# A change to a kernel

A Trainium2 kernel in raw Bass. Each change is traced through the code before it is run; then its result is given, and at the end why.

## The inputs

From the reference program:

~~~python
D_MODEL = 1024
BATCH = 1
SEQ = 512
DEPTH = 1
DEC_BATCH = 8
DEC_SEQ = 4
PAST_LEN = 4096
PAGE_SIZE = 128
D_CONV = D_MODEL
CONV_WIDTH = 31
CONV_BUF = CONV_WIDTH - 1
M_HEADS = 4
D_M = 2 * D_MODEL
DV = D_M // M_HEADS
DK = DV // 2
D_QK = M_HEADS * DK
D_FF = 4 * D_MODEL
CHUNK = 128
EPS = 1e-6
FGATE_BIAS_INIT = 3.0
IN_SIZES = (D_CONV, D_CONV, D_QK, D_QK, D_M, D_M, M_HEADS, M_HEADS, D_MODEL, D_MODEL)
D_IN = sum(IN_SIZES)
kernel_name = "conformer_mlstm_gated_hybrid_step"
_drawn_inputs = setup_inputs
def setup_inputs(seed: int = 0) -> dict:
    key = jax.random.key(seed)
    ks = jax.random.split(key, 32)
    nrm = jax.random.normal
    f32 = jnp.float32
    x_prompt = nrm(ks[0], (BATCH, SEQ, D_MODEL), f32)
    x_sample = nrm(ks[1], (DEC_BATCH, DEC_SEQ, D_MODEL), f32)
    state_conv = nrm(ks[2], (DEPTH, DEC_BATCH, CONV_BUF, D_CONV), f32)
    state_C = 0.1 * nrm(ks[3], (DEPTH, DEC_BATCH, M_HEADS, DV, DK), f32)
    state_n = 0.5 * nrm(ks[4], (DEPTH, DEC_BATCH, M_HEADS, DK), f32)
    state_m = nrm(ks[5], (DEPTH, DEC_BATCH, M_HEADS), f32)
    def gain(k, n):
        return 1.0 + 0.05 * nrm(k, (DEPTH, n), f32)
    f_start = sum(IN_SIZES[:7])
    b_in = 0.02 * nrm(ks[8], (DEPTH, D_IN), f32)
    b_in = b_in.at[:, f_start:f_start + M_HEADS].add(FGATE_BIAS_INIT)
    return {
        "x_prompt": x_prompt,
        "x_sample": x_sample,
        "state_conv": state_conv,
        "state_C": state_C,
        "state_n": state_n,
        "state_m": state_m,
        "g_pre_mix": gain(ks[6], D_MODEL),
        "w_in": nrm(ks[7], (DEPTH, D_MODEL, D_IN), f32) * D_MODEL ** -0.5,
        "b_in": b_in,
        "w_dw": nrm(ks[9], (DEPTH, CONV_WIDTH, D_CONV), f32) * CONV_WIDTH ** -0.5,
        "b_dw": 0.02 * nrm(ks[10], (DEPTH, D_CONV), f32),
        "g_cln": gain(ks[11], D_CONV),
        "b_cln": 0.02 * nrm(ks[12], (DEPTH, D_CONV), f32),
        "w_conv_out": nrm(ks[13], (DEPTH, D_CONV, D_MODEL), f32) * D_CONV ** -0.5,
        "g_mh": gain(ks[14], D_M),
        "w_m_out": nrm(ks[15], (DEPTH, D_M, D_MODEL), f32) * D_M ** -0.5,
        "w_o": nrm(ks[16], (DEPTH, D_MODEL, D_MODEL), f32) * D_MODEL ** -0.5,
        "g_post_mix": gain(ks[17], D_MODEL),
        "g_pre_ff": gain(ks[18], D_MODEL),
        "w_ff1": nrm(ks[19], (DEPTH, D_MODEL, D_FF), f32) * D_MODEL ** -0.5,
        "b_ff1": 0.02 * nrm(ks[20], (DEPTH, D_FF), f32),
        "w_ff2": nrm(ks[21], (DEPTH, D_FF, D_MODEL), f32) * D_FF ** -0.5,
        "b_ff2": 0.02 * nrm(ks[22], (DEPTH, D_MODEL), f32),
        "g_post_ff": gain(ks[23], D_MODEL),
    }
def setup_inputs(seed=0):
    import zlib
    import numpy as np
    out = dict(_drawn_inputs(seed))
    spreads = {}
    factors = {'b_cln': 5.042, 'b_ff1': 4.228, 'b_ff2': 6.01}
    for name, (base, spread) in spreads.items():
        noise = np.random.default_rng([zlib.crc32(name.encode()), seed]).standard_normal(out[name].shape)
        drawn = base * np.exp(spread * noise) if base else spread * noise
        out[name] = __import__('jax').numpy.asarray(drawn.astype(out[name].dtype))
    for name, factor in factors.items():
        out[name] = (out[name] * factor).astype(out[name].dtype)
    return out
~~~

## The kernel

This version passes the check below. Parts that the changes do not touch are left out, as marked.

~~~python
import math
import concourse.bass as bass
from concourse import mybir
from contextlib import ExitStack
P = 128
D_MODEL = 1024
KT = D_MODEL // P
SEQ = 512
DEC_B, DEC_T = 8, 4
NS = DEC_B * DEC_T
TT = SEQ + NS
FRONT = 256
# ... lines 13 to 24 left out
DV, DK = 512, 256
VT, QT = DV // P, DK // P
# ... lines 27 to 31 left out
PERHEAD = 2 * QT + 2 * VT
# ... lines 33 to 49 left out
S_CONV = S_GATE + KT
S_MEM = S_CONV + KT // 2
S_OUT = S_MEM + KT // 2
S_FF = S_OUT + KT // 2
S_HALF = HID // 2 + KT // 2
COLS = {}
_at = 0
for _name, _n in (("b_ug", 8), ("b_ua", 8), ("b_q", 8), ("b_k", 8), ("b_o", 16), ("b_gc", 8), ("b_gm", 8),
                  ("b_dw", 8), ("g_cln", 8), ("b_cln", 8), ("g_pre_mix", 8), ("g_mh", 16), ("g_post_mix", 8),
                  ("g_pre_ff", 8), ("b_ff1", 32), ("b_ff2", 8), ("g_post_ff", 8)):
    COLS[_name] = _at
    _at += _n
N_COLS = _at
R_NEGM, R_M, R_WINTER, R_WK, R_DEC = 0, TT, 2 * TT, 2 * TT + NS, 2 * TT + 2 * NS
N_ROW = R_DEC + DEC_B
PT_AT = [0, 512, 896, 1152]
N_PT = 1280
ORDER = [0, 2, 4, 6, 1, 3, 5, 7]
QUAD = 4
APART = NS + NS // QUAD
# ... lines 70 to 76 stand in the diff
DVE_PER_HEAD = 78
SQUARES_BEHIND = {2: (0, 1, 2), 3: (3, 4, 5), 4: (6, 7)}
class Steps:
    def __init__(self):
        self.n, self.off = 0, 0
    def loop(self, i, per):
        self.start, self.per, self.off = self.n, per, i * per
    def leave(self, turns):
        assert self.n - self.start == self.per, (self.n - self.start, self.per)
        self.n, self.off = self.start + self.per * turns, 0
    def add(self):
        self.n += 1
        return self.off + self.n
def hybrid_layer(nc, xT, wstream, w_gates, cols, b_gates, b_v, w_dw, hist, c_in, n_in, m_in,
                 yT, conv_p, conv_s, c_p, n_p, m_p, c_s, n_s, m_s):
    f32, f32r = mybir.dt.float32, mybir.dt.float32r
    ALU = mybir.AluOpType
    ACT = mybir.ActivationFunctionType
    X = mybir.AxisListType.X
    rows_dram = nc.dram_tensor("head_rows", (HEADS, N_ROW), f32, kind="Internal").ap()
    ctx = ExitStack()
    with ctx:
        cursor = [4224]
        def at(name, shape, dt, where=None):
            size = 4
            for n in shape[1:]:
                size *= n
            size = (size + 31) // 32 * 32
            where_ = cursor[0] if where is None else where
            t = nc.alloc_sbuf_tensor_at(name, shape, dt, offset=where_)
            if where is None:
                cursor[0] += size
            assert max(cursor[0], where_ + size) <= 229344, (name, cursor[0])
            return t
        wraw = at("wraw", [P, 2, KT, P], f32)
        whi = at("whi", [P, RING, KT, P], f32r)
        wlo = at("wlo", [P, RING, KT, P], f32r)
# ... lines 114 to 119 stand in the diff
        own = at("own", [NS, DEC_B], f32)
        nold = at("nold", [P, HEADS, QT, DEC_B], f32)
        nnew = at("nnew", [P, HEADS, QT, DEC_B], f32)
        npn = at("npn", [P, HEADS, QT], f32)
        eps = at("eps", [P, 1], f32)
        tiny = at("tiny", [P, 1], f32)
        ln_share = at("ln_share", [P, 1], f32)
        warm = at("warm", [P, 1], f32)
        acol = at("acol", [P, ST + 1, HEADS], f32)
        wkcol = at("wkcol", [NS, HEADS], f32)
        mcol = at("mcol", [P, HEADS], f32)
        sel = at("sel", [P, NS], f32)
        asmp = at("asmp", [P, KT, NS], f32, cursor[0])
        rst = at("rst", [P, TT], f32)
        xa0 = cursor[0]
        ahi = at("ahi", [P, KT, TT], f32r)
        alo = at("alo", [P, KT, TT], f32r)
        mhi = at("mhi", [P, 2 * KT, TT], f32r, xa0)
        hm0 = cursor[0]
        hm = at("hm", [P, 2 * KT, TT], f32)
# ... lines 140 to 147 left out
        packp = at("packp", [P, KT, HIST], f32, hm0 + (2 * KT - 4) * TT * 4 + KT * DEC_B * HIST * 4)
        u0 = cursor[0]
        u = at("u", [P, KT, UCOLS], f32)
        y = at("y", [P, KT, TT], f32, u0)
        kept = at("kept", [P, 3, TT], f32, u0 + KT * TT * 4)
        tmp0 = cursor[0]
        vtok = at("vtok", [P, ST + 1, DV], f32)
        pt = at("pt", [P, N_PT], f32)
        kw = at("kw", [P, ST, DK], f32)
        hs0 = cursor[0]
        hs = at("hs", [P, DV], f32)
        kwh = at("kwh", [NS, DK], f32r, hs0)
        kwl = at("kwl", [NS, DK], f32, hs0 + DK * 4)
        qT = at("qT", [P, QT, TT], f32)
        kT = at("kT", [P, QT, TT], f32)
        hb = at("hb", [P, N_ROW], f32)
        wkp = at("wkp", [P, ST], f32)
        bv = at("bv", [P, DV], f32)
        ksum = at("ksum", [P, DK], f32)
        raw0 = cursor[0] - KT * TT * 4
        ghi = at("ghi", [P, KT, TT], f32r, raw0)
# ... lines 169 to 174 stand in the diff
        qn = at("qn", [P, QT, P], f32)
        pts = at("pts", [NS, P], f32)
        nd = at("nd", [P, QT, DEC_B], f32)
        kr = at("kr", [P, QT, DEC_B], f32)
        glo = at("glo", [P, KT, TT], f32r, cursor[0])
        kws = at("kws", [NS, DK], f32, cursor[0])
        hsq = at("hsq", [P, DV], f32, cursor[0])
        cst = at("cst", [P, VT, DK], f32, cursor[0])
        kst = at("kst", [96, DEC_B, DK], f32r)
        vst = at("vst", [96, DV], f32r)
        sst = at("sst", [P, 8], f32)
        accp = at("accp", [P, 2, SEQ], f32)
        kn = at("kn", [P, QT, NS], f32, cursor[0])
        accs = at("accs", [P, 2, NS], f32)
        crg = at("crg", [P, C_RING, QT, DV], f32)
        rw = tmp0
        row = {}
        for name in ("ig", "fg", "ex", "B", "a", "M", "one"):
            row[name] = at("row_" + name, [HEADS, TT], f32, rw)
            rw += TT * 4
        rout = at("rout", [HEADS, N_ROW], f32, rw)
# ... lines 196 to 213 left out
        side = ctx.enter_context(nc.psum_tensor("side", [P, 4, 512], f32))
# ... lines 215 to 218 left out
        def sem(name):
            return ctx.enter_context(nc.semaphore(name))
        x_in = [sem(f"x_in{s}") for s in range(KT // 2)]
        col_in, const_in, gate_in, hist_in = sem("col_in"), sem("const_in"), sem("gate_in"), sem("hist_in")
        raw_in = [sem(f"raw_in{s}") for s in range(2)]
        hb_in, bv_in, x2_in = sem("hb_in"), sem("bv_in"), sem("x2_in")
        c_loaded = [sem(f"c_loaded{s}") for s in range(C_RING)]
        c_saved = [sem(f"c_saved{s}") for s in range(C_RING)]
        rows_out, conv_saved, cst_saved, small_saved, out_saved = (sem(n) for n in (
            "rows_out", "conv_saved", "cst_saved", "small_saved", "out_saved"))
        hi_done, lo_done, chunk_done = sem("hi_done"), sem("lo_done"), sem("chunk_done")
        ready = [sem(f"ready{s}") for s in range(2)]
        drained = [sem(f"drained{s}") for s in range(2)]
        pool_step, dve_step, ex_ready = sem("pool_step"), sem("dve_step"), sem("ex_ready")
        sq_ready, sq_added, stat_ready = sem("sq_ready"), sem("sq_added"), sem("stat_ready")
        conv_packed, ghi_ready, glo_ready, x_stat = sem("conv_packed"), sem("ghi_ready"), sem("glo_ready"), sem("x_stat")
        one_ready = sem("one_ready")
        sig_done, u_full = sem("sig_done"), sem("u_full")
        ms_ready, root_ready, table_in = sem("ms_ready"), sem("root_ready"), sem("table_in")
        asmp_ready, raw_used, vsum_ready, kts_ready, kws_ready = (sem(n) for n in (
            "asmp_ready", "raw_used", "vsum_ready", "kts_ready", "kws_ready"))
        tile_ready, opnd_hi, opnd_lo = sem("tile_ready"), sem("opnd_hi"), sem("opnd_lo")
        gw_hi, gw_lo, gates_ready, fx_ready, ln_ready, rex_ready, rex_done, rows_ready, rowT_ready, rowT_used = (
            sem(n) for n in ("gw_hi", "gw_lo", "gates_ready", "fx_ready", "ln_ready", "rex_ready", "rex_done",
                             "rows_ready", "rowT_ready", "rowT_used"))
        u_done, head_done = sem("u_done"), sem("head_done")
        kt_ready, kt_used = sem("kt_ready"), sem("kt_used")
        st_ready, w_diag, w_ready, pt_ready = sem("st_ready"), sem("w_diag"), sem("w_ready"), sem("pt_ready")
        expm_ready, wkp_ready, vs_hi, vs_all, kh_ready, ops_ready = (sem(n) for n in (
            "expm_ready", "wkp_ready", "vs_hi", "vs_all", "kh_ready", "ops_ready"))
        den_ready, den_squared, sden_ready, sden_abs = sem("den_ready"), sem("den_squared"), sem("sden_ready"), sem("sden_abs")
# ... lines 250 to 255 stand in the diff
        np_used, nn_ready = sem("np_used"), sem("nn_ready")
        wsum_ready, ksum_ready, d_ready, cc_ready, cst_ready = (sem(n) for n in (
            "wsum_ready", "ksum_ready", "d_ready", "cc_ready", "cst_ready"))
        conv_ready, mean_ready, xc_ready, cn_ready, csg_ready = (sem(n) for n in (
            "conv_ready", "mean_ready", "xc_ready", "cn_ready", "csg_ready"))
        mem_hi, mem_lo, mixed = sem("mem_hi"), sem("mem_lo"), sem("mixed")
        o_front, o_square, o_added, o_stat, ff_front, y_front, kept_front = (sem(n) for n in (
            "o_front", "o_square", "o_added", "o_stat", "ff_front", "y_front", "kept_front"))
        y_normed, x1_ready, hid_scaled, hid_pos = sem("y_normed"), sem("x1_ready"), sem("hid_scaled"), sem("hid_pos")
        hidsq_ready, hid_hi, hid_lo = sem("hidsq_ready"), sem("hid_hi"), sem("hid_lo")
        half_done, y_half, sq_half, half_added = (sem(n) for n in ("half_done", "y_half", "sq_half", "half_added"))
        early_scaled, late_scaled, sum_ready = sem("early_scaled"), sem("late_scaled"), sem("sum_ready")
        late_gain = sem("late_gain")
        out_early, out_added, out_copied = sem("out_early"), sem("out_added"), sem("out_copied")
        block = ctx.enter_context(nc.Block())
        def c(name, j):
            return col[:, bass.ds(COLS[name] + j, 1)]
        def tile(buf, j, lo=0, n=TT):
            return buf[:, bass.ds(j, 1), lo:lo + n]
        def wait_filled(eng, h, name):
# ... lines 276 to 345 left out
        def _(pool):
            pool.memset(eps[:, :], EPS).then_inc(pool_step, 1)
            pool.memset(ones[:, :], 1.0).then_inc(pool_step, 1)
# ... lines 349 to 454 left out
        def _(act):
            def hi(i, per, k):
# ... lines 457 to 459 left out
                act.activation(whi[:, k % RING, :, :], wraw[:, k % 2, :, :], ACT.Copy).then_inc(hi_done, 1)
# ... lines 461 to 473 left out
            def operand(j, n, dst):
                act.wait_ge(tile_ready, n + 1)
                act.activation(tile(dst, j), fr[:, 2 + j % 2:3 + j % 2, :], ACT.Copy).then_inc(opnd_hi, 1)
# ... lines 477 to 480 left out
            for q in range(KT // 2):
                act.wait_ge(x_in[q], 16)
                for j in (2 * q, 2 * q + 1):
                    act.activation(tile(ghi, j), tile(x0, j), ACT.Copy, scale=c("g_pre_mix", j)).then_inc(ghi_ready, 1)
# ... lines 485 to 503 left out
            act.activation(wghi[:, :, :], wg[:, :, :], ACT.Copy).then_inc(gw_hi, 1)
# ... lines 505 to 531 left out
                                       bias=c("b_ug", j)).then_inc(drained[0], 1)
                    for step in after.get(k, ()):
                        step()
                act.wait_ge(drained[1], 2 * i + 2)
                act.wait_ge(chunk_done, 4 * i + 4)
            for k in range(4):
                hi(1, 4, k + 3)
                if k % 2 == 0:
                    gated(2 + k // 2)
                if k == 1:
                    gate_exp()
                    gate_log()
            act.wait_ge(u_full, 4)
            glu(2, {1: (gate_weights,)})
            glu(3)
            act.wait_ge(rowT_ready, 1)
            for s in range(ST + 1):
                n = P if s < ST else NS
                act.activation(acol[0:n, s, :], side[0:n, 3, 4 * s:4 * s + 4], ACT.Copy).then_inc(rowT_used, 1)
            act.activation(wkcol[:, :], side[0:NS, 3, 20:24], ACT.Copy).then_inc(rowT_used, 1)
            for j in range(QUAD):
                act.activation(mcol[NS * j:NS * (j + 1), :], side[0:NS, 3, 24:28], ACT.Exp, scale=-1.0).then_inc(rowT_used, 1)
            act.wait_ge(const_in, 32)
            act.wait_ge(pool_step, 24)
            with act.Fori(0, HEADS) as h:
                def use(name):
                    return wait_filled(act, h, name)
                def was_drained(name):
                    wait_drained(act, h, name)
                def split(k):
                    hi(h, PERHEAD, C_HEAD + k)
                def split_value(k):
                    act.wait_ge(raw_used, 2 * h + (k // 2 + 1))
                    act.wait_ge(chunk_done, PERHEAD * h + (C_HEAD + 4 + k - RING + 1))
                    act.activation(whi[:, k, :, :], wraw[:, k % 2, :, :], ACT.Copy).then_inc(hi_done, 1)
                split(3)
                act.wait_ge(hb_in, 16 * h + 16)
                act.activation(hb[:, R_M:R_M + SEQ], hb[:, R_M:R_M + SEQ], ACT.Exp, bias=ln_share[:, :], scale=-2.0).then_inc(expm_ready, 1)
                act.wait_ge(rowT_used, ST + 6)
                act.activation(wkp[:, :], acol[:, 0:ST, bass.ds(h, 1)].rearrange("p s a -> p (s a)"), ACT.Exp,
                               bias=hb[:, R_NEGM + SEQ - 1:R_NEGM + SEQ]).then_inc(wkp_ready, 1)
                for s in range(ST - 1):
                    act.activation(pt[:, PT_AT[s] + P:PT_AT[s] + SEQ - P * s], hb[:, R_NEGM + P * (s + 1):R_NEGM + SEQ],
                                   ACT.Exp, bias=acol[:, s, bass.ds(h, 1)]).then_inc(w_ready, 1)
                split_value(0)
                split_value(1)
                s = use("k0")
                act.activation(kT[:, 0:1, :], slot(s), ACT.Identity, bias=c("b_k", 2 * h)).then_inc(drained[s], 1)
# ... lines 580 to 592 left out
                act.activation(kws[:, :], side[0:NS, 3, 0:DK], ACT.Copy, scale=wkcol[:, bass.ds(h, 1)]).then_inc(kws_ready, 1)
                act.wait_ge(kws_ready, h + 1)
                act.activation(kwh[:, :], kws[:, :], ACT.Copy).then_inc(kh_ready, 1)
                act.wait_ge(wkp_ready, h + 1)
                for half in range(2):
                    act.wait_ge(kt_ready, 2 * h + (half + 1))
                    for q in (2 * half, 2 * half + 1):
                        act.activation(kw[:, q, :], side[:, half, DK * (q % 2):DK * (q % 2 + 1)], ACT.Copy,
# ... lines 601 to 604 left out
                for q in range(3):
                    part = kwl[:, :] if q == 2 else kwh[:, :].bitcast(f32)
                    for n, b in enumerate(ORDER):
                        act.activation(kst[NS * q:NS * (q + 1), n, :], part, ACT.Copy, scale=own[:, b:b + 1]).then_inc(kst_ready, 1)
# ... lines 609 to 611 left out
                act.activation(vst[0:NS, :], vtok[0:NS, ST, :], ACT.Copy).then_inc(vs_hi, 1)
                act.activation(vst[64:96, :], vtok[0:NS, ST, :], ACT.Copy).then_inc(vs_all, 1)
                act.wait_ge(den_ready, h + 1)
                act.activation(sqacc[:, :], side[:, 0, :], ACT.Square, scale=SHARE ** 0.5).then_inc(den_squared, 1)
                act.activation(warm[:, :], eps[:, :], ACT.Sigmoid).then_inc(table_in, 1)
                split(10)
                for k in range(VT):
# ... lines 619 to 624 left out
                    if k == 1:
                        act.wait_ge(sden_ready, h + 1)
                        act.activation(sst[:, 0:1], side[:, 2, 0:1], ACT.Abs).then_inc(sden_abs, 1)
                        act.activation(npn[:, bass.ds(h, 1), :], side[:, 2:3, P:P + QT], ACT.Copy).then_inc(np_used, 1)
                act.preload_act_table_set("natural_log_exp_and_others")
                def weighted_square(k):
                    s = use(f"pv{k}")
                    if k >= 2:
                        act.wait_ge(hsum_ready, VT * h + (k - 1))
                    act.activation(sqh[:, k % 2, :], psum[s][:, 0, :], ACT.Square).then_inc(hsq_ready, 1)
                def state_out(half):
                    act.wait_ge(cc_ready, 2 * h + (half + 1))
                    act.activation(cst[:, 2 * half:2 * half + 2, :].rearrange("p a k -> p (a k)"), side[:, half, :],
                                   ACT.Copy).then_inc(cst_ready, 1)
                weighted_square(0)
                act.wait_ge(snum_ready, h + 1)
                act.wait_ge(srec_ready, h + 1)
                apart(act)
                act.activation(hs[:, :], side[:, 3, :], ACT.Copy, scale=sst[:, 1:2]).then_inc(hs_ready, 1)
                act.wait_ge(hs_ready, h + 1)
                act.activation(hsq[:, :], hs[:, :], ACT.Square, accum_out=sst[:, 2:3]).then_inc(hs_sq, 1)
                act.wait_ge(hs_sq, h + 1)
                act.activation(sst[:, 3:4], sst[:, 2:3], ACT.Ln, bias=eps[:, :], scale=1.0 / DV).then_inc(hs_var, 1)
                act.wait_ge(hs_var, h + 1)
                act.activation(sst[:, 4:5], sst[:, 3:4], ACT.Exp, scale=-0.5).then_inc(hs_std, 1)
                act.wait_ge(hs_std, h + 1)
                act.activation(hs[:, :], hs[:, :], ACT.Copy, scale=sst[:, 4:5]).then_inc(hs_norm, 1)
                weighted_square(1)
# ... lines 653 to 658 stand in the diff
                act.wait_ge(var_ready, h + 1)
                act.activation(sqacc[:, :], sqacc[:, :], ACT.Exp, scale=-0.5).then_inc(std_ready, 1)
                act.wait_ge(conv_saved, 16 * 2)
                act.wait_ge(conv_sum, 2 * h + 2)
                apart(act)
                for q in range(2):
                    act.activation(tile(u, 2 * h + q, 0, SEQ), accp[:, q:q + 1, :], ACT.Copy).then_inc(conv_copied, 1)
                    act.activation(tile(u, 2 * h + q, SEQ, NS), accs[:, q:q + 1, :], ACT.Identity, bias=c("b_dw", 2 * h + q)).then_inc(conv_copied, 1)
            act.wait_ge(head_done, HEADS)
            act.wait_ge(cst_saved, 16 * HEADS)
            for s in range(C_RING):
                act.wait_ge(c_saved[s], 16 * (DEC_B // C_RING) * HEADS)
            for j in range(KT):
                hi(0, 4, C_GATE + j + 3)
                act.wait_ge(chunk_done, C_GATE + j + 1)
                act.activation(tile(sgm, j), slot(j % 2), ACT.Sigmoid, bias=c("b_gm", j)).then_inc(drained[j % 2], 1)
                for m in SQUARES_BEHIND.get(j, ()):
                    act.wait_ge(xc_ready, m + 1)
                    squares(m + KT, tile(u, m), m % 4, 4)
                if j == 5:
                    root(2, stat_ready, 1)
            with act.Fori(0, KT // 4) as i:
                for k in range(4):
# ... lines 682 to 688 left out
                    act.activation(tile(bhi, j), tile(u, j), ACT.Copy).then_inc(opnd_hi, 1)
                    act.wait_ge(chunk_done, 4 * i + (C_GATE + KT + k + 1))
                    act.activation(tile(yc, j), slot(k % 2), ACT.Sigmoid, bias=c("b_gc", j)).then_inc(drained[k % 2], 1)
            with act.Fori(0, KT // 4) as i:
                for k in range(4):
# ... lines 694 to 697 left out
                    for q in range(2):
                        act.activation(tile(mhi, 8 * i + 2 * k + q), tile(hm, 8 * i + 2 * k + q), ACT.Copy).then_inc(mem_hi, 1)
            with act.Fori(0, KT // 2) as i:
                for k in range(4):
                    hi(i, 4, C_MEM + k + 3)
                    if k % 2 == 1:
# ... lines 704 to 706 left out
                        act.activation(tile(bhi, j), tile(yc, j), ACT.Copy).then_inc(opnd_hi, 1)
            for j in range(KT - 2):
# ... lines 709 to 711 left out
                act.activation(tile(y, j), slot(j % 2), ACT.Copy, scale=c("g_post_mix", j)).then_inc(drained[j % 2], 1)
# ... lines 713 to 716 left out
            def o_copied(s, g, done):
                act.activation(y[:, KT - 2 + s, slice(*PARTS[g])], piece(psum[s], g), ACT.Copy,
# ... lines 719 to 725 left out
            def operand_hi(g, j):
                part = slice(*PARTS[g])
                act.wait_ge(x1_ready, KT * g + j + 1)
                act.activation(ahi[:, j, part], yc[:, j, part], ACT.Copy, scale=c("g_pre_ff", j)).then_inc(opnd_hi, 1)
            def keep(k, g):
                act.activation(kept[:, k, slice(*PARTS[g])], piece(psum[k] if k < 2 else side[:, 2:4, :], g),
                               ACT.Copy).then_inc(drained[k % 2] if g == 1 else kept_front, 1)
# ... lines 733 to 771 left out
            def hidden(n, j, bias, b):
# ... lines 773 to 776 left out
                act.activation(tile(hidhi, j), fr[:, 2 + b:3 + b, :], ACT.Copy).then_inc(hid_hi, 1)
# ... lines 778 to 817 left out
            def late_gained(j):
                act.activation(y[:, j, EARLY:TT], y[:, j, EARLY:TT], ACT.Copy, scale=c("g_post_ff", j)).then_inc(late_gain, 1)
# ... lines 820 to 831 left out
            for n in range(ADDED):
                act.wait_ge(sum_ready, n + 1)
                act.activation(y[:, n, EARLY:TT], sum_bank(n), ACT.Copy).then_inc(out_copied, 1)
# ... lines 835 to 837 left out
        def _(dve):
# ... lines 839 to 843 left out
            def lo(i, per, k):
                dve.wait_ge(hi_done, per * i + (k + 1))
                V.tensor_tensor(wlo[:, k % RING, :, :], wraw[:, k % 2, :, :], whi[:, k % RING, :, :].bitcast(f32),
                                ALU.subtract).then_inc(lo_done, 1)
# ... lines 848 to 858 left out
            def operand_pair(j):
# ... lines 860 to 862 left out
                V.tensor_tensor(tile(alo, j), fr[:, 2 + j % 2:3 + j % 2, :], tile(ahi, j).bitcast(f32),
                                ALU.subtract).then_inc(opnd_lo, 1)
            def gained_lo(j):
                dve.wait_ge(ghi_ready, j + 1)
                V.scalar_tensor_tensor(tile(glo, j), tile(x0, j), c("g_pre_mix", j), tile(ghi, j).bitcast(f32), ALU.mult,
                                       ALU.subtract).then_inc(glo_ready, 1)
# ... lines 869 to 908 left out
            V.tensor_tensor(wglo[:, :, :], wg[:, :, :], wghi[:, :, :].bitcast(f32), ALU.subtract).then_inc(gw_lo, 1)
            dve.wait_ge(opnd_hi, 1)
            V.tensor_tensor(tile(alo, 0), fr[:, 2:3, :], tile(ahi, 0).bitcast(f32), ALU.subtract).then_inc(opnd_lo, 1)
# ... lines 912 to 947 left out
            def gate_decay():
                dve.wait_ge(ln_ready, 1)
                lf = mark(V.scalar_tensor_tensor(row["fg"][:, :], row["fg"][:, :], 0.0, row["ex"][:, :], ALU.min, ALU.subtract))
# ... lines 951 to 953 left out
            def gate_max():
                n = mark(V.tensor_tensor(row["a"][:, :], row["ig"][:, :], row["B"][:, :], ALU.subtract))
# ... lines 956 to 962 left out
            def gate_rows():
# ... lines 964 to 966 left out
                V.tensor_tensor(rout[:, R_WINTER:R_WK].rearrange("h (b t) -> h b t", t=DEC_T),
                                m0[:, :].rearrange("h (b a) -> h b a", a=1).broadcast_to([HEADS, DEC_B, DEC_T]), seq("M"),
                                ALU.subtract).then_inc(rex_ready, 1)
                V.tensor_tensor(rout[:, R_WK:R_DEC].rearrange("h (b t) -> h b t", t=DEC_T), seq("a"),
                                seq("M")[:, :, DEC_T - 1:DEC_T].broadcast_to([HEADS, DEC_B, DEC_T]), ALU.subtract).then_inc(rex_ready, 1)
                V.tensor_tensor(rout[:, R_DEC:N_ROW], m0[:, :], last, ALU.subtract).then_inc(rex_ready, 1)
# ... lines 973 to 995 left out
            with dve.Fori(0, HEADS) as h:
# ... lines 997 to 1080 left out
                for s_ in range(ST):
                    s = use(f"v{s_}")
                    V.tensor_tensor(vtok[:, s_, :], psum[s][:, 0, :], bv[:, :], ALU.add).then_inc(drained[s], 1)
                    if s_ == 0:
                        dve.wait_ge(kh_ready, h + 1)
                        V.tensor_tensor(kwl[:, :], kws[:, :], kwh[:, :].bitcast(f32), ALU.subtract).then_inc(kl_ready, 1)
# ... lines 1087 to 1095 left out
                    if s_ == 2:
# ... lines 1097 to 1111 left out
                        w = mark(V.tensor_tensor(sqacc[:, P:SEQ], pt[:, P:SEQ], pt[:, PT_AT[1]:PT_AT[2]], ALU.add))
                        dve.wait_ge(dve_step, w)
                        w = mark(V.tensor_tensor(sqacc[:, 2 * P:SEQ], sqacc[:, 2 * P:SEQ], pt[:, PT_AT[2]:PT_AT[3]], ALU.add))
                        dve.wait_ge(dve_step, w)
                        V.tensor_tensor(sqacc[:, 3 * P:SEQ], sqacc[:, 3 * P:SEQ], pt[:, PT_AT[3]:N_PT], ALU.add).then_inc(wsum_ready, 1)
# ... lines 1117 to 1123 left out
                V.tensor_tensor(vst[NS:2 * NS, :], vtok[0:NS, ST, :], vst[0:NS, :].bitcast(f32), ALU.subtract).then_inc(ops_ready, 1)
                dve.wait_ge(den_squared, h + 1)
                V.scalar_tensor_tensor(sqacc[:, :], hb[:, R_M:R_M + SEQ], CAP, sqacc[:, :], ALU.min, ALU.max).then_inc(d_ready, 1)
# ... lines 1127 to 1131 left out
                for k in range(VT):
# ... lines 1133 to 1135 left out
                        update(1)
                    if k == 1:
                        update(2)
                        update(3)
                    split(11 + k)
                    taps(*O_TAPS[k])
                    if k == 1:
                        dve.wait_ge(sden_abs, h + 1)
                        sd = mark(V.tensor_tensor(sst[:, 0:1], sst[:, 0:1], mcol[:, hh], ALU.max))
                        dve.wait_ge(dve_step, sd)
                        V.reciprocal(sst[:, 1:2], sst[:, 0:1]).then_inc(srec_ready, 1)
                for k in range(VT):
                    s = USES.index(f"pv{k}") % 2
                    dve.wait_ge(hsq_ready, VT * h + (k + 1))
                    d = tile(hm, 4 * h + k, 0, SEQ)
                    if k < VT - 1:
                        V.tensor_tensor(d, d, psum[s][:, 0:1, :], ALU.mult).then_inc(drained[s], 1)
                    if k >= 1:
                        dve.wait_ge(hsum_ready, VT * h + k)
                    else:
                        dve.wait_ge(d_ready, h + 1)
# ... lines 1157 to 1162 stand in the diff
                taps(27, WIDTH - 1)
                taps(WIDTH - 1, WIDTH)
                dve.wait_ge(hst_ready, h + 1)
                for k in range(VT):
                    d = tile(hm, 4 * h + k, SEQ, NS)
                    V.scalar_tensor_tensor(d, side[:, 3:4, NS * k:NS * (k + 1)], c("g_mh", 4 * h + k), d, ALU.mult,
                                           ALU.mult).then_inc(hst_used, 1)
                dve.wait_ge(std_ready, h + 1)
                was_drained("pv3")
                apart(dve)
                for k in range(VT):
                    d = tile(hm, 4 * h + k, 0, SEQ)
                    ins = V.scalar_tensor_tensor(d, d, c("g_mh", 4 * h + k), sqacc[:, :].rearrange("p (a t) -> p a t", a=1), ALU.mult, ALU.mult)
                    if k < VT - 1:
                        mark(ins)
                    else:
                        ins.then_inc(head_done, 1)
                dve.wait_ge(conv_copied, 4 * h + 4)
            st.leave(HEADS)
            dve.wait_ge(head_done, HEADS)
            dve.wait_ge(cst_saved, 16 * HEADS)
# ... lines 1184 to 1200 left out
            def centred(j):
                V.tensor_tensor(tile(u, j, 0, TT), tile(u, j, 0, TT), mu[:, :].rearrange("p (a t) -> p a t", a=1),
                                ALU.subtract).then_inc(xc_ready, 1)
# ... lines 1204 to 1214 left out
            with dve.Fori(0, KT // 4) as i:
                for k in range(4):
# ... lines 1217 to 1222 left out
                    V.tensor_tensor(tile(blo, j), tile(u, j), tile(bhi, j).bitcast(f32), ALU.subtract).then_inc(opnd_lo, 1)
            with dve.Fori(0, KT // 4) as i:
                for k in range(4):
                    lo(i, 4, C_CONV + k + 3)
                    j = 4 * i + k
                    for q in range(2):
                        m = 8 * i + 2 * k + q
                        dve.wait_ge(mem_hi, m + 1)
                        V.tensor_tensor(tile(mlo, m), tile(hm, m), tile(mhi, m).bitcast(f32), ALU.subtract).then_inc(mem_lo, 1)
                    dve.wait_ge(chunk_done, 4 * i + (C_CONV + k + 1))
                    V.tensor_tensor(tile(yc, j), slot(k % 2), tile(yc, j), ALU.mult).then_inc(drained[k % 2], 1)
            with dve.Fori(0, KT // 2) as i:
                for k in range(4):
                    lo(i, 4, C_MEM + k + 3)
                    if k % 2 == 1:
# ... lines 1238 to 1243 left out
                        V.tensor_tensor(tile(blo, j), tile(yc, j), tile(bhi, j).bitcast(f32), ALU.subtract).then_inc(opnd_lo, 1)
# ... lines 1245 to 1269 left out
            def operand_lo(g, j):
                part = slice(*PARTS[g])
                dve.wait_ge(opnd_hi, 3 * KT + KT * g + j + 1)
                V.scalar_tensor_tensor(alo[:, j, part], yc[:, j, part], c("g_pre_ff", j), ahi[:, j, part].bitcast(f32), ALU.mult,
                                       ALU.subtract).then_inc(opnd_lo, 1)
# ... lines 1275 to 1308 left out
            def remainder(n, j, b):
                dve.wait_ge(hid_hi, n + 1)
                V.tensor_tensor(tile(hidlo, j), fr[:, 2 + b:3 + b, :], tile(hidhi, j).bitcast(f32),
                                ALU.subtract).then_inc(hid_lo, 1)
# ... lines 1313 to 1387 left out
        def _(pe):
            def mm(out, lhsT, rhs, start, stop, check=False):
                return pe.matmul(out, lhsT, rhs, start=start, stop=stop, skip_group_check=check)
            def part(s, w, xhi, xlo, kt, first=True, last=True, x_at=0):
                for n, (a, b) in enumerate(((whi, xhi), (whi, xlo), (wlo, xhi))):
                    for g in range(2):
                        ins = mm(piece(psum[s] if s < 2 else side[:, 2:4, :], g), a[:, w, kt, :], b[:, x_at + kt, slice(*PARTS[g])],
# ... lines 1395 to 1407 left out
            def column_sums(src, banks):
                for g in range(2):
                    ins = mm(piece(side[:, banks:banks + 2, :], g), ones[:, :], src[:, slice(*PARTS[g])], True, True)
                return ins
            pe.wait_ge(pool_step, 2)
            for _ in range(WARM):
                mm(side[:, 2, 0:P], ones[:, :], ones[:, :], True, True)
# ... lines 1415 to 1419 left out
            def passes(s, kt, pairs):
                for a, b in pairs:
                    for g in range(2):
                        ins = mm(piece(psum[s], g), a[:, s, kt, :], b[:, kt, slice(*PARTS[g])], kt == 0 and (a, b) == (whi, ghi),
# ... lines 1424 to 1451 left out
            glu(0, 3, ghi, glo)
            pe.wait_ge(root_ready, 1)
            pe.wait_ge(gw_lo, 1)
            n = 0
            for kt in range(KT):
                for a, b in ((wghi, ghi), (wghi, glo), (wglo, ghi)):
                    for g in range(2):
                        ins = mm(piece(side[0:36, 0:2, :], g), a[:, kt, :], b[:, kt, slice(*PARTS[g])], n == 0, n == 3 * KT - 1)
                    n += 1
            ins.then_inc(gates_ready, 1)
            for k in range(4):
                glu(1, k, ghi, glo)
            pe.wait_ge(opnd_lo, KT)
            for i in range(2, KT // 2):
                for k in range(4):
                    glu(i, k, ahi, alo)
            pe.wait_ge(rows_ready, 1)
            for s in range(ST + 1):
                n_ = P if s < ST else NS
                pe.transpose(side[0:n_, 3, 4 * s:4 * s + 4], row["a"][:, P * s:P * s + n_], ident[0:4, 0:4])
            pe.transpose(side[0:NS, 3, 20:24], rout[:, R_WK:R_DEC], ident[0:4, 0:4])
            pe.transpose(side[0:NS, 3, 24:28], rout[:, R_M + SEQ:R_M + TT], ident[0:4, 0:4]).then_inc(rowT_ready, 1)
            pe.wait_ge(asmp_ready, 1)
            pe.wait_ge(pool_step, 24)
            with pe.Fori(0, HEADS) as h:
                def use(name):
                    n = USES.index(name)
                    free(n % 2, USES_HEAD * h + (S_HEAD + n // 2))
                    return n % 2
                def was_drained(name):
                    wait_drained(pe, h, name)
                def chunk(name, k):
                    w = ring(h, PERHEAD, C_HEAD + k)
                    s = use(name)
                    product(s, w, ahi, alo).then_inc(chunk_done, 1)
                def sample_values(i):
                    for s in range(2):
                        pe.wait_ge(raw_in[s], 8 * PERHEAD * h + 16 * ((C_HEAD + 4 + 2 * i) // 2 + 1))
                    for kt in range(KT):
                        j = kt % QUAD
                        ins = mm(side[NS * j:NS * (j + 1), 2, 2 * P * i:2 * P * (i + 1)].rearrange("p (c m) -> p c m", m=P),
                                 asmp[:, kt, :], wraw[:, :, kt, :], kt < QUAD, kt >= KT - QUAD)
                    ins.then_inc(raw_used, 1)
                for k, name in enumerate(("q0", "q1")):
                    chunk(name, k)
                pe.wait_ge(hi_done, PERHEAD * h + (C_HEAD + 4))
                for i, k, at_ in ((0, 2, 3), (1, 3, 6)):
# ... lines 1499 to 1505 left out
                def values(q, chunks):
                    s = USES.index(f"v{q}") % 2
                    n = 0
                    for kt in range(KT):
                        for a, b in ((whi, ahi), (whi, alo), (wlo, ahi)):
                            ins = mm(psum[s][:, 0, P * chunks.start:P * chunks.stop].rearrange("p (c m) -> p c m", m=P),
# ... lines 1512 to 1514 left out
                def scores():
# ... lines 1516 to 1518 left out
                    for q in range(ST + 1):
                        bank, at_ = ST_AT[q]
                        n_, w_ = (P, SEQ - P * q) if q < ST else (NS, NS)
                        for kk in range(QT):
                            ins = mm(side[0:n_, bank, at_:at_ + w_], kT[:, kk, P * q:P * q + n_], qT[:, kk, P * q:P * q + w_],
# ... lines 1524 to 1553 left out
                def readout(i):
# ... lines 1555 to 1557 left out
                    for kk in range(QT):
                        for j in range(QUAD):
                            n = QUAD * i + j
                            b = ORDER[n]
                            ins = mm(side[NS * j:NS * (j + 1), 3, :], qm[:, kk, NS * b:NS * (b + 1)], crg[:, n % C_RING, kk, :],
                                     i == 0 and kk == 0, i == 1 and kk == QT - 1)
                    return ins
                def outer(n):
                    s = use(f"cu{n}")
                    for kk in range(QT):
                        ins = mm(psum[s][:, kk, :], kst[:, n, P * kk:P * (kk + 1)], vst[:, :], True, True)
                    ins.then_inc(ready[s], 1)
                def weighted(k):
                    s = use(f"pv{k}")
                    for q in range(ST):
                        ins = mm(psum[s][:, 0, P * q:SEQ], vtok[:, q, P * k:P * (k + 1)], pt[:, PT_AT[q]:PT_AT[q] + SEQ - P * q],
                                 q == 0, q == ST - 1)
                    ins.then_inc(ready[s], 1)
                def new_state(v, tiles=range(ST)):
                    half, r = divmod(v, 2)
                    for q in tiles:
                        ins = mm(side[:, half, DK * r:DK * (r + 1)], vtok[:, q, P * v:P * (v + 1)], kw[:, q, :], q == 0, q == ST - 1)
# ... lines 1580 to 1583 left out
                mm(side[:, 0, 0:P], ones[:, :], pt[:, 0:P], True, True)
                mm(side[:, 0, P:SEQ], ones[:, :], sqacc[:, P:SEQ], True, True).then_inc(den_ready, 1)
# ... lines 1586 to 1591 left out
                mm(side[:, 3, :], pts[:, :], vtok[0:NS, ST, :], False, False)
# ... lines 1593 to 1596 left out
                for kk in range(QT):
                    mm(side[:, 2, P + kk:P + kk + 1], ksum[:, P * kk:P * (kk + 1)], ones[:, 0:1], True, True)
                mm(side[:, 2, 0:1], pts[:, :], ones[0:NS, 0:1], True, False)
                for kk in range(QT):
                    ins = mm(side[:, 2, 0:1], qn[:, kk, :], ones[:, 0:1], False, kk == QT - 1)
                ins.then_inc(sden_ready, 1)
                outer(3)
                chunk("o2", 10)
                chunk("o3", 11)
                pe.wait_ge(den_squared, h + 1)
                new_state(0)
                weighted(0)
                readout(1).then_inc(snum_ready, 1)
                outer(4)
                for k in range(1, VT):
                    if k < VT - 1:
                        outer(4 + k)
                        new_state(k)
                    weighted(k)
                outer(7)
                new_state(VT - 1)
                pe.wait_ge(hs_norm, h + 1)
                apart(pe)
# ... lines 1620 to 1628 stand in the diff
                product(k % 2, w, xhi, xlo, arrive=arrive).then_inc(chunk_done, 1)
            for k in range(KT):
                alternate(0, k, C_GATE, S_GATE, ahi, alo)
                if k == 2:
                    pe.wait_ge(conv_ready, 1)
                    column_sums(mu, 2).then_inc(mean_ready, 1)
                if k == 5:
                    pe.wait_ge(sq_added, 2 * KT)
                    column_sums(sqs, 0).then_inc(stat_ready, 1)
            with pe.Fori(0, KT // 4) as i:
                for k in range(4):
                    alternate(i, k, C_GATE + KT, S_GATE + KT // 2, ahi, alo)
            with pe.Fori(0, KT // 4) as i:
                for k in range(4):
                    alternate(i, k, C_CONV, S_CONV, bhi, blo, (opnd_lo, KT) if k == 0 else None)
            def double(i, k, c0, s0, xhi, xlo, made):
                w = ring(i, 4, c0 + k)
                s = k // 2
                if k % 2 == 0:
                    free(s, i + s0)
# ... lines 1649 to 1655 left out
            def half_part(s, w, g, xhi, xlo, kt):
                for n, (a, b) in enumerate(((whi, xhi), (whi, xlo), (wlo, xhi))):
                    ins = mm(piece(psum[s] if s < 2 else side[:, 2:4, :], g), a[:, w, kt, :], b[:, kt, slice(*PARTS[g])],
# ... lines 1659 to 1666 left out
            for s in range(2):
                w = (C_OUT + KT - 2 + s) % RING
                for kt in range(KT):
                    ins = half_part(s, w, 1, bhi, blo, kt)
                    if s == 0 and kt == 2:
                        pe.wait_ge(o_added, 2)
                        mm(piece(side, 0), ones[:, :], sqs[:, 0:FRONT], True, True).then_inc(o_stat, 1)
                ins.then_inc(chunk_done, 1)
            pe.wait_ge(o_added, 3)
            mm(piece(side, 1), ones[:, :], sqs[:, FRONT:TT], True, False)
            pe.wait_ge(sq_ready, 3 * KT)
            mm(piece(side, 1), ones[:, :], fr[:, 1, FRONT:TT], False, True).then_inc(sq_added, 2)
            for f in range(2):
                cf = C_FF + PERHALF * f
                sf = S_FF + S_HALF * f
                if f == 0:
# ... lines 1683 to 1694 left out
                    for g in range(2):
                        mm(piece(side, g), ones[:, :], sqs[:, slice(*PARTS[g])], True, False)
                    pe.wait_ge(sq_ready, 4 * KT)
                    for g in range(2):
                        ins = mm(piece(side, g), ones[:, :], fr[:, 3, slice(*PARTS[g])], False, True)
# ... lines 1700 to 1708 left out
            def half_product(g, k):
# ... lines 1710 to 1712 left out
                for kt in range(KT):
                    for n, (a, b) in enumerate(((whi, hidhi), (whi, hidlo), (wlo, hidhi))):
                        ins = mm(in_bank(s, g), a[:, w, kt, :], b[:, KT * (k % 2) + kt, part],
# ... lines 1716 to 1724 left out
            mm(side[:, 0, 0:EARLY], ones[:, :], sqs[:, 0:EARLY], True, True).then_inc(stat_ready, 1)
            for k in range(1, 4):
                half_product(1, k)
            def residual(n):
                mm(sum_bank(n), ident[:, :], yc[:, n, EARLY:TT], True, False)
            def result(n):
                pe.wait_ge(late_scaled, n + 1)
                mm(sum_bank(n), ident[:, :], y[:, n, EARLY:TT], False, True).then_inc(sum_ready, 1)
            pe.wait_ge(half_added, 3)
            mm(side[:, 1, 0:LATE], ones[:, :], sqs[:, EARLY:TT], True, False)
# ... lines 1735 to 1737 left out
            mm(side[:, 1, 0:LATE], ones[:, :], fr[:, 1, EARLY:TT], False, True).then_inc(stat_ready, 1)
# ... lines 1739 to 1743 left out
def kernel(x_prompt, x_sample, state_conv, state_C, state_n, state_m, g_pre_mix, w_in, b_in, w_dw, b_dw, g_cln, b_cln,
# ... lines 1745 to 1787 left out
    outs = dict(yT=(P, KT, TT), conv_p=(P, KT, HIST), conv_s=(P, KT, DEC_B, HIST), c_p=(HEADS, VT, P, DK), n_p=(P, HEADS, QT),
# ... lines 1789 to 1807 left out
~~~

## The check

Each version is built for the chip and then run in the instruction-level simulator with its race detector on. The run must end, and the outputs must be finite and agree with the reference within bounds. A version can fail by a data race, a semaphore race, a deadlock, NaN or inf, wrong values, a read of memory that it has not written, or a refusal by the build. The simulator fills memory that was never written with NaN and refuses most reads of bytes that still belong to an earlier tile.

## Change 1, to the kernel above

~~~diff
--- before.py
+++ after.py
@@ -70,7 +70,7 @@
 ST_AT = [(0, 0), (1, 0), (2, 0), (1, 384), (2, 256)]
 V_TAPS = [(6, 9), (9, 11)]
 O_TAPS = [(14, 16), (16, 16), (16, 22), (22, 24)]
-PV_TAPS = [(24, 25), (25, 26), (26, 27), (27, 27)]
+PV_TAPS = [(24, 26), (26, 27), (27, 27), (27, 27)]
 UPDATES = [(4, 5), (6,), (), (7,)]
 SHARE = EPS * DV / P
 CAP = SHARE * 1e36
@@ -114,6 +114,7 @@
         col = at("col", [P, N_COLS], f32)
         wdw = at("wdw", [P, KT, WIDTH], f32)
         ones = at("ones", [P, P], f32)
+        ones_r = at("ones_r", [P, P], f32r, cursor[0] - P * 4)
         ident = at("ident", [P, P], f32)
         causal = at("causal", [P, P], f32)
         causal_s = at("causal_s", [NS, DEC_B, DEC_T], f32)
@@ -169,6 +170,7 @@
         sq2 = at("sq2", [P, 2, TT], f32, tmp0)
         sg = at("sg", [P, TT], f32, cursor[0])
         sqh = at("sqh", [P, 2, SEQ], f32)
+        sqr = at("sqr", [P, 2, SEQ], f32r, cursor[0] - 2 * SEQ * 4)
         swin = at("swin", [P, DEC_B, DEC_T, WIDTH], f32, cursor[0] - 2 * SEQ * 4)
         sqacc = at("sqacc", [P, SEQ], f32)
         qm = at("qm", [P, QT, DEC_B * NS], f32)
@@ -250,6 +252,7 @@
         srec_ready, conv_sum, conv_copied = sem("srec_ready"), sem("conv_sum"), sem("conv_copied")
         snum_ready, hs_ready, hs_sq, hs_var, hs_std, hs_norm, hst_ready, hst_used = (sem(n) for n in (
             "snum_ready", "hs_ready", "hs_sq", "hs_var", "hs_std", "hs_norm", "hst_ready", "hst_used"))
+        hsum_hi, hsum_lo = sem("hsum_hi"), sem("hsum_lo")
         hsq_ready, hsum_ready, ss_ready, var_ready, std_ready = (sem(n) for n in (
             "hsq_ready", "hsum_ready", "ss_ready", "var_ready", "std_ready"))
         kl_ready, kst_ready = sem("kl_ready"), sem("kst_ready")
@@ -653,6 +656,8 @@
                 state_out(0)
                 weighted_square(2)
                 weighted_square(3)
+                act.wait_ge(hsum_ready, VT * h + VT)
+                act.activation(sqr[:, 0, :], sqacc[:, :], ACT.Copy).then_inc(hsum_hi, 1)
                 state_out(1)
                 act.wait_ge(ss_ready, h + 1)
                 act.activation(sqacc[:, :], side[:, 2, :], ACT.Ln, bias=tiny[:, :], scale=1.0 / DV).then_inc(var_ready, 1)
@@ -1157,6 +1162,8 @@
                     V.tensor_tensor(sqacc[:, :], sqacc[:, :], sqh[:, k % 2, :], ALU.add).then_inc(hsum_ready, 1)
                     if k == VT - 1:
                         V.tensor_tensor(d, d, psum[s][:, 0:1, :], ALU.mult).then_inc(drained[s], 1)
+                        dve.wait_ge(hsum_hi, h + 1)
+                        V.tensor_tensor(sqr[:, 1, :], sqacc[:, :], sqr[:, 0, :].bitcast(f32), ALU.subtract).then_inc(hsum_lo, 1)
                     for n in UPDATES[k]:
                         update(n)
                     taps(*PV_TAPS[k])
@@ -1620,9 +1627,11 @@
                 for k in range(VT):
                     ins = mm(side[:, 3, NS * k:NS * (k + 1)], hs[:, P * k:P * (k + 1)], sel[:, :], True, True)
                 ins.then_inc(hst_ready, 1)
-                pe.wait_ge(hsum_ready, VT * h + VT)
                 pe.wait_ge(np_used, h + 1)
-                mm(side[:, 2, :], ones[:, :], sqacc[:, :], True, True).then_inc(ss_ready, 1)
+                pe.wait_ge(hsum_hi, h + 1)
+                mm(side[:, 2, :], ones_r[:, :], sqr[:, 0, :], True, False)
+                pe.wait_ge(hsum_lo, h + 1)
+                mm(side[:, 2, :], ones_r[:, :], sqr[:, 1, :], False, True).then_inc(ss_ready, 1)
             def alternate(i, k, c0, s0, xhi, xlo, arrive=None):
                 w = ring(i, 4, c0 + k)
                 free(k % 2, 2 * i + (s0 + k // 2))
~~~

### Trace

1. The diff, in order.
- `PV_TAPS` goes from 1,1,1,0 taps to 2,1,0,0.
- `ones_r`, f32r, [P, P], at `cursor[0] - P * 4`.
- `sqr`, f32r, [P, 2, SEQ], at `cursor[0] - 2 * SEQ * 4`.
- Two semaphores, `hsum_hi` and `hsum_lo`.
- ACT: a wait on `hsum_ready`, a Copy of `sqacc` into `sqr[:, 0, :]`, increment of `hsum_hi`.
- DVE: a wait on `hsum_hi`, a subtract into `sqr[:, 1, :]`, increment of `hsum_lo`.
- PE: the single fp32 product into side bank 2 becomes two f32r products, and its `hsum_ready` wait becomes waits on `hsum_hi` and `hsum_lo`.

2. Taps. The old ranges cover 24, 25, 26; the new ones cover (24,26) and (26,27), again 24, 25, 26. The later calls start at 27, so no tap is lost or repeated. Empty ranges already exist, for example `(16, 16)` in `O_TAPS`. `Steps.leave` asserts `DVE_PER_HEAD` = 78 marks. The body of `taps` is left out; if marks are per tap the count is unchanged. Nothing printed makes it depend on the number of calls.

3. Address of `ones_r`. `ones` has 128*4 = 512 bytes per partition, already a multiple of 32, so the cursor stands 512 past its start. `cursor[0] - P * 4` is exactly that start. A given `where` does not move the cursor, so `ident` keeps its place. The bytes are written by `pool.memset(ones[:, :], 1.0).then_inc(pool_step, 1)`, the second pool step. PE has `pe.wait_ge(pool_step, 2)` at its start and 24 before the head loop. The new read is ordered, and 1.0 needs no mantissa bits, so reading it as f32r is exact. Whether the builder wants an f32r producer for these bytes is not in the printed lines, and the Trainium skill does not say.

4. Address of `sqr`. `sqh` takes 2*512*4 = 4096 bytes, and `sqr` starts at its start. `swin` uses the same expression afterwards; the cursor has not moved, so it keeps its place too, at 8*4*31*4 = 3968 bytes. So `sqr` slot 0 equals `sqh` slot 0, and slot 1 equals slot 1. No space is added.

5. Does writing `sqr[:, 0, :]` destroy a square still needed? Head 0: ACT writes `sqh` slots 0,1,0,1 for k = 0..3. DVE adds each into `sqacc` with an increment of `hsum_ready`. ACT waits for VT*0+4 = 4, so all four adds have completed, including k=2 on slot 0 and k=3 on slot 1. Middle head h=2 waits for 12, last head h=3 for 16. These are the totals after those heads, so no earlier increment can satisfy them. The copy also sees the final `sqacc`.

6. DVE neighbours at k=3. The add into `sqacc` increments `hsum_ready` to 4h+4; the product on d drains the pv3 slot; then `dve.wait_ge(hsum_hi, h + 1)`. The vector page of the Trainium skill warns that a same-engine read after write is unsafe without a semaphore. The chain here is add -> `hsum_ready` -> ACT copy -> `hsum_hi` -> subtract, which covers both `sqacc` and `sqr[:, 0, :]`. The write into slot 1 overlays `sqh[:, 1, :]`, last read by the k=3 add, which the same chain covers. The subtract has two SBUF inputs and an f32r output, the form that `lo` already uses, all starting at partition 0.

7. Could the new waits form a cycle? ACT before its new wait needs `state_out(0)` (`cc_ready` 2h+1) and squares 2 and 3. Square 3 needs `ready` of pv3 and `hsum_ready` 4h+2. PE issues `weighted(3)` before `outer(7)` and before its new waits. The slot sequence printed in PE is pv0, cu4, cu5, pv1, cu6, pv2, pv3, cu7. With alternating slots, pv3 follows cu6, drained by `update(6)` at DVE k=1, and cu7 follows pv2, drained at k=2. Neither depends on k=3. DVE increments `hsum_ready` to 4h+4 before it waits on `hsum_hi`, so ACT goes on. `update(7)` comes after that wait; the next use of the cu7 slot is later than `ss_ready` in the PE program. `state_out(1)` follows the copy and is not needed by `hsum_hi`. PE reaches `hs_norm` without either new semaphore, since ACT increments it before `weighted_square(1)`. No cycle appears.

8. PE and bank 2. Before the first product PE waits on `np_used`, so ACT's reads of `side[:, 2:3, P:P + QT]` and, earlier on the same queue, `side[:, 2, 0:1]` are done. The removed `hsum_ready` wait is implied by `hsum_hi`, which ACT increments only after waiting for 4h+4. First product: start True, 512 columns, one whole bank. Second: start False, stop True, same bank. No other matmul stands between them, so the written bits are set on the whole bank and the second adds. ACT's Ln waits for `ss_ready` from the second; the PSUM and TensorE pages of the Trainium skill state that matmuls finish in program order, so the first is complete too.

9. Does ACT's Ln overwrite `sqacc` under a reader? Readers are now ACT's copy and DVE's subtract. Ln waits for `ss_ready`, which is after `hsum_lo`, which the subtract increments. `std_ready` and `head_done` follow. Closed.

10. Who next writes the bytes of `sqr`? PE now reads them until `ss_ready`, later than the former last reader, the k=3 add. In the next head `weighted_square(0)` on ACT comes after its own wait on `ss_ready` h+1. A DVE writer of `swin` in the next head comes after `dve.wait_ge(std_ready, h + 1)`, hence after both products. The writer and reader of `swin` are in left-out lines; if another engine writes them behind `hsum_ready` alone, a race with the PE reads would be possible. After the loop every visible user follows `head_done`.

11. Values. hi is `sqacc` rounded to f32r, lo is the remainder, itself rounded; ones are exact, so only a very small part of each term is lost. `CAP` = 1e-6*512/128*1e36 = 4e30 stays within the fp32 exponent range, and the sum over 128 partitions is about 5e32. The following Ln and exponent of -0.5 do not magnify relative error.

12. Legality. Both operands of each product are f32r, K=128, M=128, N=512, output fp32 in one bank. ACT with an f32r output is used already for `whi` and `vst`.

13. Weighing. No printed line leads to a certain fault. The remaining risks are the unseen `swin` writer and the producer of `ones_r` in the builder's eyes. The riskiest new access is PE's read of `sqr[:, 1, :]` over the bytes of `sqh`; `pe.wait_ge(hsum_lo, h + 1)` opens it and ACT's and DVE's later waits behind `ss_ready` close it. The forecast is that the version passes.

Verdict before the run: it passes the check (chance of passing: 72 in 100).

### Result

The version read memory that it had not written, or went out of bounds.

~~~text
RuntimeError: Attempt to read data for sbuf tensor ones_r_55 (id: 12) accessed memory that's potentially conflicting with
  - ones_54 (line 106, 
~~~

## Trying a fix

The message, cut after `line 106,`, says that a read of `ones_r_55` (id 12) touches bytes that conflict with `ones_54`. Change 1 puts `ones_r` at `cursor[0] - P * 4`, exactly the 512 bytes of `ones`. Only `pool.memset(ones[:, :], 1.0)` writes them, under the name `ones`; nothing writes `ones_r` before PE's products read it. `sqr` over `sqh` differs: both its slots are written as `sqr` first. One repair is to give `ones_r` its own written, f32r-rounded values while `ones` stays whole. Space is unknown, so bytes 1024 to 1535 of `rst` serve: `asmp` already takes the first KT*NS*4 = 1024 of its 2176 bytes for the heads, so `rst` is likely dead there. ACT can copy after `asmp_ready`.

~~~diff
--- before.py
+++ after.py
@@ -115,5 +115,4 @@
         wdw = at("wdw", [P, KT, WIDTH], f32)
         ones = at("ones", [P, P], f32)
-        ones_r = at("ones_r", [P, P], f32r, cursor[0] - P * 4)
         ident = at("ident", [P, P], f32)
         causal = at("causal", [P, P], f32)
@@ -132,4 +131,5 @@
         sel = at("sel", [P, NS], f32)
         asmp = at("asmp", [P, KT, NS], f32, cursor[0])
+        ones_r = at("ones_r", [P, P], f32r, cursor[0] + KT * NS * 4)
         rst = at("rst", [P, TT], f32)
         xa0 = cursor[0]
@@ -557,4 +557,6 @@
             act.wait_ge(const_in, 32)
             act.wait_ge(pool_step, 24)
+            act.wait_ge(asmp_ready, 1)
+            act.activation(ones_r[:, :], ones[:, :], ACT.Copy).then_inc(hsum_hi, 1)
             with act.Fori(0, HEADS) as h:
                 def use(name):
@@ -1163,5 +1165,5 @@
                     if k == VT - 1:
                         V.tensor_tensor(d, d, psum[s][:, 0:1, :], ALU.mult).then_inc(drained[s], 1)
-                        dve.wait_ge(hsum_hi, h + 1)
+                        dve.wait_ge(hsum_hi, h + 2)
                         V.tensor_tensor(sqr[:, 1, :], sqacc[:, :], sqr[:, 0, :].bitcast(f32), ALU.subtract).then_inc(hsum_lo, 1)
                     for n in UPDATES[k]:
@@ -1629,5 +1631,5 @@
                 ins.then_inc(hst_ready, 1)
                 pe.wait_ge(np_used, h + 1)
-                pe.wait_ge(hsum_hi, h + 1)
+                pe.wait_ge(hsum_hi, h + 2)
                 mm(side[:, 2, :], ones_r[:, :], sqr[:, 0, :], True, False)
                 pe.wait_ge(hsum_lo, h + 1)
~~~

`ones_r` is now written under its own name as f32r. Its copy brings `hsum_hi` to 1, and head h's copy brings it to h+2, which PE and DVE await, so both writes precede the products. No space or semaphore is added. The next writer of `rst` likely follows `head_done`, itself after `ss_ready`. The risk is a left-out reader of `rst` columns 256 to 383 not ordered before `asmp_ready`, or one inside the heads; the overlay of `asmp` makes that unlikely. Chance of passing: 77 in 100.

The patched version passed the check.

The run confirms that the version passes with `ones_r` written under its own name; it was not run on a chip. The patch cures the ownership fault and keeps both f32r products. It gives up the free overlay for one more ACT copy and a wait on `asmp_ready`, whose need was not tested alone. Placing the tensor over `rst` was a guess at left-out lines, which this run bears out. `sqr` needs no such mend.

## Why change 1 failed

The rule that decides the case is in the stated check: most reads of bytes that still belong to an earlier tile are refused, this one among them. The tensor that last wrote the bytes owns them, and equal addresses do not pass that ownership on. Before the change PE read the ones as `ones`, the name under which the memset had written them.

On a chip (not run) only the checker appears to object. The memset is ordered before the read by `pe.wait_ge(pool_step, 2)`, the bytes already hold 1.0, and 1.0 loses nothing in reduced precision.

The trace in hindsight. Step 3 went wrong. It quoted the memset of `ones` and concluded "The new read is ordered", which is true. But it also assumed that a write under one name serves a read under another name over the same bytes. `sqr` shows the contrast: ACT and DVE write `sqr[:, 0, :]` and `sqr[:, 1, :]` under that name before PE reads them. The old kernel took f32r data as fp32 through `.bitcast(f32)`, which keeps the tensor.

Step 3 did raise a doubt, but only about an f32r producer that the builder might want. Step 13 carried it as a leftover risk while naming `sqr[:, 1, :]` the riskiest access. Its sentence "No printed line leads to a certain fault" is false: under the stated check, the address of `ones_r`, the memset under the name `ones` and the lack of any write to `ones_r` lead to the refusal. The possible `swin` race of step 10 lies in an overlay that the patched version keeps, and that version passed. The recounts in steps 4, 5, 7 and 11 hold.

To carry over. When a change adds a second tensor over the bytes of an existing one, find the instruction that writes it under the new name before its first read. Ordering and correct bytes under the old name do not satisfy this checker.
